# A change to a kernel

A Trainium2 kernel in Tile. Each change is traced through the code before it is run; then its result is given, and at the end why.

## The inputs

From the reference program:

~~~python
D_MODEL = 2048
BATCH = 1
SEQ = 256
DEPTH = 2
HEAD_DIM = 128
N_GROUPS = 4
GROUP_HEADS = (D_MODEL // HEAD_DIM) // N_GROUPS
GROUP_WIDTH = GROUP_HEADS * HEAD_DIM
MIX_WIDTH = N_GROUPS * GROUP_WIDTH
DIFF_HEADS = GROUP_HEADS
DIFF_QK_DIM = HEAD_DIM // 2
CONV_CH = GROUP_WIDTH
CONV_WIDTH = 31
GQA_Q_HEADS = GROUP_HEADS
GQA_KV_HEADS = GROUP_HEADS // 2
NA_HEADS = GROUP_HEADS
NA_KH_MAX = 8
NA_KW = 16
GRID_W = 64
Q_BLOCK = 128
ROPE_THETA = 10000.0
FFN_HIDDEN = ((8 * D_MODEL + 3 * 256 - 1) // (3 * 256)) * 256
EPS = 1e-6
SPLIT_SIZES = (
    DIFF_HEADS * 2 * DIFF_QK_DIM, DIFF_HEADS * 2 * DIFF_QK_DIM, DIFF_HEADS * HEAD_DIM,
    2 * CONV_CH,
    GQA_Q_HEADS * HEAD_DIM, GQA_KV_HEADS * HEAD_DIM, GQA_KV_HEADS * HEAD_DIM,
    NA_HEADS * HEAD_DIM, NA_HEADS * HEAD_DIM, NA_HEADS * HEAD_DIM,
)
IN_COLS = sum(SPLIT_SIZES)
kernel_name = "hybrid_parallel_heads_encoder"
_drawn_inputs = setup_inputs
def setup_inputs(seed: int = 0) -> dict:
    key = jax.random.key(seed)
    ks = jax.random.split(key, 24)
    L, D, F = DEPTH, D_MODEL, FFN_HIDDEN
    f32 = jnp.float32
    def nrm(k, shape, scale):
        return jax.random.normal(k, shape, f32) * scale
    def gain(k, shape):
        return 1.0 + 0.05 * jax.random.normal(k, shape, f32)
    return {
        "x": nrm(ks[0], (BATCH, SEQ, D), 1.0),
        "norm_mix_pre": gain(ks[1], (L, D)),
        "norm_mix_post": gain(ks[2], (L, D)),
        "norm_ffn_pre": gain(ks[3], (L, D)),
        "norm_ffn_post": gain(ks[4], (L, D)),
        "w_in": nrm(ks[5], (L, D, IN_COLS), D ** -0.5),
        "w_out": nrm(ks[6], (L, MIX_WIDTH, D), MIX_WIDTH ** -0.5),
        "diff_lambda": nrm(ks[7], (L, 4, DIFF_QK_DIM), 0.1),
        "diff_subln": gain(ks[8], (L, HEAD_DIM)),
        "conv_dw": nrm(ks[9], (L, CONV_WIDTH, CONV_CH), CONV_WIDTH ** -0.5),
        "conv_dw_b": nrm(ks[10], (L, CONV_CH), 0.02),
        "conv_ln_g": gain(ks[11], (L, CONV_CH)),
        "conv_ln_b": nrm(ks[12], (L, CONV_CH), 0.02),
        "conv_pw": nrm(ks[13], (L, CONV_CH, CONV_CH), CONV_CH ** -0.5),
        "conv_pw_b": nrm(ks[14], (L, CONV_CH), 0.02),
        "gqa_q_norm": gain(ks[15], (L, HEAD_DIM)),
        "gqa_k_norm": gain(ks[16], (L, HEAD_DIM)),
        "na_rpb": nrm(ks[17], (L, NA_HEADS, 2 * NA_KH_MAX - 1, 2 * NA_KW - 1), 0.1),
        "ffn_gate": nrm(ks[18], (L, D, F), D ** -0.5),
        "ffn_up": nrm(ks[19], (L, D, F), D ** -0.5),
        "ffn_down": nrm(ks[20], (L, F, D), F ** -0.5),
    }
def setup_inputs(seed=0):
    import zlib
    import numpy as np
    out = dict(_drawn_inputs(seed))
    spreads = {}
    factors = {'conv_ln_b': 3.811, 'gqa_q_norm': 8.0, 'gqa_k_norm': 8.0, 'na_rpb': 2.898}
    for name, (base, spread) in spreads.items():
        noise = np.random.default_rng([zlib.crc32(name.encode()), seed]).standard_normal(out[name].shape)
        drawn = base * np.exp(spread * noise) if base else spread * noise
        out[name] = __import__('jax').numpy.asarray(drawn.astype(out[name].dtype))
    for name, factor in factors.items():
        out[name] = (out[name] * factor).astype(out[name].dtype)
    return out
~~~

## The kernel

This version passes the check below. Parts that the changes do not touch are left out, as marked.

~~~python
import math
from contextlib import ExitStack
import numpy as np
import concourse.bass as bass
import concourse.tile as tile
from concourse import mybir
from concourse._compat import with_exitstack
from concourse.masks import make_identity
F32 = mybir.dt.float32
F32R = mybir.dt.float32r
AF = mybir.ActivationFunctionType
ALU = mybir.AluOpType
AX = mybir.AxisListType
PSUM = bass.MemoryType.PSUM
DRAM = bass.MemoryType.DRAM
P = 128
L = 2
S = 256
T = S // P
D = 2048
KD = D // P
FF = 5632
NJ = FF // 512
KF = FF // P
EPS = 1e-6
TAPS = 31
PAD = TAPS // 2
GRID = 64
HD = 128
RPB = 15 * 31
SLOTS = 15
NRAW = 3
NSPLIT = 6
CONV_LEAD = 1.5
LATENCY = 0.4
FIRST_X = ((0, 0, 0), (1, 0, 1), (4, 1, 0), (6, 1, 1), (8, 0, 2), (11, 0, 3), (13, 1, 2), (15, 1, 3))
RAMP = 3
FIRST, REGULAR, LAST = [5, 5, 6], [4, 4, 4, 4], [4, 4, 3, 5]
LC_AT = 12
HOP = 0.0
IN_ORDER = "BCADV"
OUT_ORDER = "CBAD"
class Unit:
    def __init__(self, phase, pair, k, raw, half):
        self.phase, self.pair, self.k, self.raw, self.half = phase, pair, k, raw, half
        self.hi = self.lo = None
class Raw:
    def __init__(self, k, parts, gain):
        self.k, self.parts, self.gain = k, parts, gain
        self.tile = None
class Step:
    def __init__(self, phase, pair, tok, unit, banks):
        self.phase, self.pair, self.tok, self.unit, self.banks = phase, pair, tok, unit, banks
        self.first = self.last = self.frees = False
        self.pre = []
class Paced:
    def __init__(self, trunk, engine, name):
        self.trunk, self.engine, self.name = trunk, engine, name
    def __getattr__(self, op):
        f = getattr(self.engine, op)
        def issue(*args, **kw):
            sized = args[:2] if op.startswith("reduce") else args[:1] or [kw["out"]]
            n = max(int(np.prod(x.shape[1:])) for x in sized)
            self.trunk.spend(self.name, op, n, args, kw)
            return f(*args, **kw)
        return issue
class Engines:
    def __init__(self, trunk, nc):
        self.tensor = Paced(trunk, nc.tensor, "PE")
        self.vector = Paced(trunk, nc.vector, "DVE")
        self.scalar = Paced(trunk, nc.scalar, "ACT")
        self.gpsimd = Paced(trunk, nc.gpsimd, "Pool")
        self.sync, self.queue = nc.sync, nc.scalar
class Trunk:
    def __init__(self, ctx, tc, a):
        self.tc, self.a = tc, a
        self.nc = Engines(self, tc.nc)
        self.at = {"PE": 0.0, "ACT": 0.0, "DVE": 0.0, "Pool": 0.0}
        self.until_last, self.last_on = 0.0, None
        self.table = None
        self.made = {}
        pool = lambda name, bufs, **kw: ctx.enter_context(tc.tile_pool(name=name, bufs=bufs, **kw))
        self.cp = pool("consts", 1)
        self.wp = pool("weights", NSPLIT)
        self.sp = pool("slots", SLOTS)
        self.tp = pool("temps", 3)
        self.pacc = pool("acc", 4, space=PSUM)
        self.psc = pool("scores", 2, space=PSUM)
        self.ptp = pool("transposes", 2, space=PSUM)
        self.pd = pool("spill", 1, space=DRAM)
        self.open = {"sc": 0, "tp": 0}
        self.gens = []
        self.units, self.raws, self.steps = [], [], []
        self.next_raw = self.next_split = self.next_lo = 0
        self.conv_work = None
        self.xT = [None] * 4
        self.x = [None] * T
        self.acc = {}
        self.uid = 0
    def name(self, s):
        self.uid += 1
        return f"{s}_{self.uid}"
    def slot(self, shape, dtype=F32, name="slot"):
        return self.sp.tile([P] + shape, dtype, tag="slot", name=self.name(name), padded_shape=None)
    def tmp(self, shape, name="tmp", dtype=F32):
        return self.tp.tile([P] + shape, dtype, tag="tmp", name=self.name(name))
    def small(self, n, name="small"):
        return self.tp.tile([P, n], F32, tag="small", bufs=12, name=self.name(name))
    def bank(self, which, shape=(512,)):
        pool = {"sc": self.psc, "tp": self.ptp}[which]
        return pool.tile([P] + list(shape), F32, tag=which, name=self.name(which))
    def claim(self, which, n=1):
        limit = 2
        while self.open[which] + n > limit:
            yield
        self.open[which] += n
    def free(self, which, n=1):
        self.open[which] -= n
    def spend(self, engine, op, n, args, kw):
        if engine == "PE":
            if op == "transpose":
                cost = 0.107
            else:
                single = args[1].dtype == F32R
                cost = n * (0.00042 if single else 0.00167)
        elif engine == "ACT":
            cost = 0.12 + n / 1200 + (0.09 if not isinstance(kw.get("scale", 1.0), float) else 0.0)
            func = args[2]
            if func in (AF.Exp, AF.Silu, AF.Sigmoid) and func != self.table:
                self.table = func
                cost += 1.3
        elif engine == "DVE":
            cost = (0.13 if op in ("scalar_tensor_tensor", "tensor_scalar") else 0.07) + n / 960
        else:
            cost = 0.7
        at = self.at
        start = max(at[engine], at["PE"])
        if engine != "PE" and self.last_on:
            start = max(start, self.until_last + (HOP if self.last_on != engine else 0.0))
        at[engine] = start + cost
        self.until_last, self.last_on = max(self.until_last, at[engine]), engine
    def mark(self, *key):
        self.made[key] = self.made.get(key, 0) + 1
    def until(self, n, *key):
        while self.made.get(key, 0) < n:
            yield
    def rsqrt(self, out, sums, n, inv):
        nc = self.nc
        m = self.small(n, "ms")
        nc.vector.tensor_scalar(m, sums, inv, EPS, op0=ALU.mult, op1=ALU.add)
        nc.gpsimd.tensor_tensor(out, m, self.mhalf[:, 0:n], op=ALU.pow)
    def split_hi_lo(self, dst, src):
        hi, lo = dst
        self.nc.scalar.activation(hi, src, AF.Copy)
        self.nc.vector.tensor_tensor(lo, src, hi.bitcast(F32), op=ALU.subtract)
    def load(self, r, pieces):
        r.tile = self.wp.tile([P, 2, 1024], F32, tag="raw", bufs=NRAW, name=self.name("raw"))
        off = 0
        for ap, width in r.parts:
            src = ap[r.k * P:(r.k + 2) * P, :].rearrange("(k p) n -> p k n", p=P)
            for i in range(pieces):
                ks = slice(2 * i // pieces, 2 * (i + 1) // pieces)
                self.nc.sync.dma_start(r.tile[:, ks, off:off + width], src[:, ks])
            off += width
    def loads_to(self, n, pieces=1):
        while self.next_raw < min(n, len(self.raws)):
            self.load(self.raws[self.next_raw], pieces)
            self.next_raw += 1
    def split_hi(self, u):
        self.until_last, self.last_on = 0.0, None
        u.hi = self.wp.tile([P, 1024], F32R, tag="hi", name=self.name("whi"))
        w, gain = u.raw.tile[:, u.half, :], u.raw.gain
        if gain is None:
            self.nc.scalar.activation(u.hi, w, AF.Copy)
        else:
            self.nc.scalar.activation(u.hi, w, AF.Copy, scale=gain[:, u.k:u.k + 1])
    def split_lo(self, u):
        self.until_last, self.last_on = 0.0, None
        u.lo = self.wp.tile([P, 1024], F32R, tag="lo", name=self.name("wlo"))
        w, gain, hi = u.raw.tile[:, u.half, :], u.raw.gain, u.hi.bitcast(F32)
        if gain is None:
            self.nc.vector.tensor_tensor(u.lo, w, hi, op=ALU.subtract)
        else:
            self.nc.vector.scalar_tensor_tensor(
                u.lo, w, gain[:, u.k:u.k + 1], hi, op0=ALU.mult, op1=ALU.subtract
            )
    def splits_to(self, n, needed):
        n = min(n, len(self.units))
        while self.next_split < n:
            r = self.next_split // 2
            self.loads_to(r + 1)
            self.split_hi(self.units[self.next_split])
            if self.next_split > self.next_lo:
                self.lo_next()
            self.next_split += 1
        while self.next_lo < min(needed + 1, n):
            self.lo_next()
    def lo_next(self):
        self.split_lo(self.units[self.next_lo])
        self.next_lo += 1
        if self.next_lo % 2 == 0:
            self.loads_to(self.next_lo // 2 + NRAW)
    def plan(self, phase, pair, parts, ks, groups, gain):
        units = []
        for k in ks[::2]:
            r = Raw(k, parts, gain)
            self.raws.append(r)
            units += [Unit(phase, pair, k, r, 0), Unit(phase, pair, k + 1, r, 1)]
        for u in units:
            u.index = len(self.units)
            self.units.append(u)
        assert sum(groups) == len(units)
        at = 0
        for g in groups:
            one_by_one = gain is None and pair == 1 and at + g == len(units)
            for tok in range(T):
                for banks in ((0,), (1,)) if one_by_one else ((0, 1),):
                    for i in range(at, at + g):
                        s = Step(phase, pair, tok, units[i], banks)
                        s.first, s.last = i == 0, i + 1 == len(units)
                        s.frees = tok == T - 1 and 1 in banks
                        self.steps.append(s)
            at += g
    def lhs(self, phase, k, tok):
        kind, l = phase
        c = k // 4
        if kind in ("in", "gu"):
            t, key = self.xT[c], ("x", phase, c, tok)
        elif kind == "out":
            t, key = self.mixT[c], ("mix", l, c)
        else:
            t, key = self.hT[c], ("h", l, c, tok)
        if key not in self.made:
            return None
        return [t[:, i, k % 4, tok * P:(tok + 1) * P] for i in range(2)]
    def products(self, s):
        nc = self.nc
        if s.first:
            for b in range(2):
                self.acc[s.phase, s.pair, s.tok, b] = self.pacc.tile(
                    [P, 512], F32, tag="acc", name=self.name("acc")
                )
        u = s.unit
        xh, xl = self.lhs(s.phase, u.k, s.tok)
        banks = [self.acc[s.phase, s.pair, s.tok, b] for b in range(2)]
        for b in s.banks:
            cs = slice(b * 512, (b + 1) * 512)
            nc.tensor.matmul(banks[b], xh, u.hi[:, cs], start=s.first, stop=False)
            nc.tensor.matmul(banks[b], xh, u.lo[:, cs], start=False, stop=False)
        for b in s.banks:
            nc.tensor.matmul(banks[b], xl, u.hi[:, b * 512:(b + 1) * 512], start=False, stop=s.last)
    def spawn(self, g):
        self.gens.append([g, 0.0])
    def tick(self):
        todo, self.gens = self.gens, []
        kept = []
        for entry in todo:
            g, ready = entry
            if ready <= self.at["PE"]:
                self.until_last, self.last_on = 0.0, None
                try:
                    next(g)
                except StopIteration:
                    continue
                entry[1] = self.until_last + LATENCY if self.until_last else 0.0
            kept.append(entry)
        self.gens = kept + self.gens
    def wait(self):
        self.at["PE"] += 0.2
        self.tick()
        self.fill()
    def fill(self):
        if self.conv_work and self.at["DVE"] < self.at["PE"] + CONV_LEAD:
            if next(self.conv_work, self) is self:
                self.conv_work = None
    def run(self):
        used = 0
        for i, s in enumerate(self.steps):
            for f in s.pre:
                f()
            self.fill()
            self.tick()
            self.splits_to(min(used + NSPLIT, i + RAMP), s.unit.index)
            self.fill()
            while self.lhs(s.phase, s.unit.k, s.tok) is None:
                self.wait()
            self.products(s)
            used += s.frees
            if s.last:
                self.done(s.phase, s.pair, s.tok, s.banks)
        while self.gens:
            self.wait()
    def constants(self):
        nc, a, c = self.nc, self.a, self.cp
        self.ident = c.tile([P, P], F32, name="ident")
        make_identity(nc, self.ident)
        self.mhalf = c.tile([P, 8], F32, name="mhalf")
        nc.vector.memset(self.mhalf, -0.5)
        gains = c.tile([P, 2, L, KD], F32, name="gains")
        nc.sync.dma_start(gains, a["gains"])
        self.gpre = {n: [gains[:, i, l] for l in range(L)] for i, n in enumerate(("in", "gu"))}
        self.rstd = c.tile([P, T], F32, name="rstd")
        self.ssx = c.tile([P, T, 4], F32, name="ssx")
        self.ssm = c.tile([P, T, 4], F32, name="ssm")
    def tables(self):
        t = self.cp.tile([P, 832], F32, name="tables")
        self.nc.sync.dma_start(t, self.a["tables"])
        at = 0
        self.rope = {}
        for n, w in (("cos_a", 64), ("sin_a", 64), ("cos_c", HD), ("sin_c", HD)):
            self.rope[n] = t[:, at:at + T * w].rearrange("p (t w) -> p t w", t=T)
            at += T * w
        self.window = t[:, at:at + GRID]
    def lambdas(self):
        nc, c = self.nc, self.cp
        both = self.slot([2048], F32, "lambda")
        n = L * 2 * 64
        nc.sync.dma_start(both[:, 0:2 * n],
                          self.a["diff_lambda"].rearrange("l a d -> (l a d)").partition_broadcast(P))
        lp = both[:, 0:2 * n].rearrange("p (l a b d) -> p l a b d", l=L, a=2, b=2)
        pr = both[:, 2 * n:3 * n].rearrange("p (l a d) -> p l a d", l=L, a=2)
        sm = self.small(2 * L, "lsum").rearrange("p (l a) -> p l a", l=L)
        self.neg_lam = c.tile([P, L], F32, name="neg_lam")
        yield
        yield
        for l in range(L):
            nc.vector.tensor_tensor(pr[:, l], lp[:, l, :, 0, :], lp[:, l, :, 1, :], op=ALU.mult)
        nc.vector.reduce_sum(sm, pr, axis=AX.X)
        yield
# ... lines 330 to 337 left out
    def lam_init(l):
        return 0.8 - 0.6 * math.exp(-0.3 * l)
    def square_sum(self, src, out, n=(512,), bias=0.0):
        junk = self.tp.tile([P] + list(n), mybir.dt.bfloat16, tag="junk", bufs=2, name=self.name("junk"))
        self.nc.scalar.activation(junk, src, AF.Square, bias=bias, accum_out=out)
    def transpose_x(self, phase, tok, c):
        nc = self.nc
        yield from self.claim("tp")
        if tok == 0:
            self.xT[c] = self.slot([2, 4, S], F32R, "xT")
        b = self.bank("tp", (4, P))
        for i in range(4):
            k = 4 * c + i
            nc.tensor.transpose(b[:, i], self.x[tok][:, k * P:(k + 1) * P], self.ident)
        dst = [self.xT[c][:, i, :, tok * P:(tok + 1) * P] for i in range(2)]
        self.split_hi_lo(dst, b)
        self.mark("x", phase, c, tok)
        yield
        self.free("tp")
    def x_stats(self, tok):
        for c in range(4):
            self.square_sum(self.x[tok][:, c * 512:(c + 1) * 512], self.ssx[:, tok, c:c + 1])
    def x_rstd(self, tok):
        m = self.small(1, "xs")
        self.nc.vector.reduce_sum(m, self.ssx[:, tok], axis=AX.X)
        self.rsqrt(self.rstd[:, tok:tok + 1], m, 1, 1.0 / D)
    def start(self):
        for tok in range(T):
            self.x[tok] = self.slot([D], F32, "x")
        self.load_x(0, 0)
        self.loads_to(1, 2)
        self.load_x(0, 1)
        self.loads_to(3)
        for c in range(2):
            self.load_x(1, c)
    def load_x(self, tok, c):
        self.nc.sync.dma_start(self.x[tok][:, c * 1024:(c + 1) * 1024],
                               self.a["x"][tok * P:(tok + 1) * P, c * 1024:(c + 1) * 1024])
    def first_x(self):
        def stats(tok):
            self.x_stats(tok)
            yield
            self.x_rstd(tok)
        for at, tok, c in FIRST_X:
            self.steps[at].pre.append(lambda tok=tok, c=c: self.spawn(self.transpose_x(("in", 0), tok, c)))
        for tok in range(T):
            self.steps[14 + 4 * tok].pre.append(lambda tok=tok: self.spawn(stats(tok)))
    def post_banks(self, phase, pair, tok, banks):
        nc = self.nc
        if tok == 0 and 0 in banks:
            self.mg[pair] = self.slot([T, 1024], F32, "mg")
        for b, o in zip(banks, banks[::-1]):
            at = 2 * pair + b
            self.square_sum(self.acc[phase, pair, tok, b], self.ssm[:, tok, at:at + 1])
            nc.vector.tensor_tensor(
                self.mg[pair][:, tok, o * 512:(o + 1) * 512], self.acc[phase, pair, tok, o],
                self.gpost[:, pair * 1024 + o * 512:pair * 1024 + (o + 1) * 512], op=ALU.mult,
            )
        yield
    def post(self, phase, tok, last):
        nc = self.nc
        m, r = self.small(1, "ps"), self.small(1, "pr")
        nc.vector.reduce_sum(m, self.ssm[:, tok], axis=AX.X)
        self.rsqrt(r, m, 1, 1.0 / D)
        def new_x(c):
            cs = slice(c * 512, (c + 1) * 512)
            nc.vector.scalar_tensor_tensor(
                self.x[tok][:, cs], self.mg[c // 2][:, tok, (c % 2) * 512:(c % 2 + 1) * 512], r,
                self.x[tok][:, cs], op0=ALU.mult, op1=ALU.add,
            )
        rows = slice(tok * P, (tok + 1) * P)
        if last:
            for c in range(4):
                new_x(c)
                nc.sync.dma_start(self.a["out"][rows, c * 512:(c + 1) * 512],
                                  self.x[tok][:, c * 512:(c + 1) * 512])
            return
        yield
        new_x(0)
        new_x(1)
        then = ("gu", phase[1]) if phase[0] == "out" else ("in", phase[1] + 1)
        for c in range(4):
            yield
            self.spawn(self.transpose_x(then, tok, c))
            if c + 2 < 4:
                new_x(c + 2)
        self.x_stats(tok)
        nc.sync.dma_start(self.xd[rows, :], self.x[tok])
        yield
        self.x_rstd(tok)
    def ffn_half(self, phase, j, tok):
        nc = self.nc
        gate, up = (self.acc[phase, j, tok, b] for b in range(2))
        h = self.tmp([512], "h")
        r = self.rstd[:, tok:tok + 1]
        nc.scalar.activation(h, gate, AF.Silu, scale=r)
        nc.vector.scalar_tensor_tensor(h, up, r, h, op0=ALU.mult, op1=ALU.mult)
        yield
        yield from self.claim("tp")
        b = self.bank("tp", (4, P))
        for i in range(4):
            nc.tensor.transpose(b[:, i], h[:, i * P:(i + 1) * P], self.ident)
        yield
        if tok == 0:
            self.hT[j] = self.slot([2, 4, S], F32R, "hT")
        self.split_hi_lo([self.hT[j][:, i, :, tok * P:(tok + 1) * P] for i in range(2)], b)
        self.mark("h", phase[1], j, tok)
        yield
        self.free("tp")
    def layer_consts(self, l):
        nc, a = self.nc, self.a
        lc = self.slot([2048], F32, "lc")
        v = self.v = {}
        self.l = l
        at = 0
        def part(n, shape):
            nonlocal at
            w = int(np.prod(shape))
            t = lc[:, at:at + w]
            at += w
            if len(shape) > 1:
                names = "abc"[:len(shape)]
                t = t.rearrange(f"p ({' '.join(names)}) -> p {' '.join(names)}", **dict(zip(names, shape)))
            v[n] = t
            return t
        for n in ("gqa_q_norm", "gqa_k_norm", "diff_subln"):
            part(n, (HD,))
        nc.sync.dma_start(lc[:, 0:at], a["heads"][l].partition_broadcast(P))
        first = at
        part("dw", (4, TAPS))
        for n in ("conv_dw_b", "conv_ln_g", "conv_ln_b", "conv_pw_b"):
            part(n, (4,))
        nc.sync.dma_start(lc[:, first:at], a["conv"][l])
        yield
        yield
        nc.vector.tensor_scalar(part("subln", (HD,)), v["diff_subln"], 1.0 - self.lam_init(l), None,
                                op0=ALU.mult)
        for n in ("q", "k"):
            g = v[f"gqa_{n}_norm"]
            cg, sg = part(f"cos_{n}", (T, HD)), part(f"sin_{n}", (T, HD))
            nc.vector.tensor_tensor(cg, self.rope["cos_c"], g.unsqueeze(1).to_broadcast([P, T, HD]),
                                    op=ALU.mult)
            gv = g.rearrange("p (b h w) -> p b h w", b=2, h=2)
            s4 = self.rope["sin_c"].rearrange("p t (b h w) -> p t b h w", b=2, h=2)
            o4 = sg.rearrange("p t (b h w) -> p t b h w", b=2, h=2)
            for h in range(2):
                for t in range(T):
                    nc.vector.tensor_tensor(o4[:, t, :, h], s4[:, t, :, h], gv[:, :, 1 - h], op=ALU.mult)
# ... lines 486 to 498 left out
    def mask_bias(self):
        nc = self.nc
        b = self.bias.rearrange("p h t r w -> p (h t r) w")
        nc.vector.tensor_tensor(b, b, self.window.unsqueeze(1).to_broadcast([P, 32, GRID]), op=ALU.min)
    def glu(self, phase, pair, tok):
# ... lines 504 to 522 left out
        self.free("tp")
        self.mark("u", phase)
        if tok == T - 1:
            yield from self.until(T, "u", phase)
            yield
            yield from self.conv()
    def conv(self):
        nc, v = self.nc, self.v
        work = self.slot([2, 4, S], F32, "conv")
        acc, aux = work[:, 0], work[:, 1]
        self.conv_work = self.taps(acc)
        while self.conv_work:
            yield
        yield
        pw = self.slot([4, 512], F32, "pw")
        nc.sync.dma_start(pw, self.a["conv_pw"][self.l].rearrange("(c p) n -> p c n", p=P))
        for t in range(T):
            ts = slice(t * P, (t + 1) * P)
            self.spawn(self.conv_norm(t, acc[:, :, ts], aux[:, :, ts]))
            yield
            yield
        yield from self.until(T, "conv", self.l)
        self.mixT[1] = self.slot([2, 4, S], F32R, "mixB")
        for o in range(4):
            yield from self.claim("tp")
# ... lines 548 to 550 left out
            yield
            hi, lo = self.mixT[1][:, 0, o], self.mixT[1][:, 1, o]
            pb = v["conv_pw_b"][:, o:o + 1]
            nc.scalar.activation(hi, b, AF.Identity, bias=pb)
            nc.vector.scalar_tensor_tensor(lo, b, pb, hi.bitcast(F32), op0=ALU.add, op1=ALU.subtract)
            yield
            self.free("tp")
        self.mark("mix", self.l, 1)
    def taps(self, acc):
        nc, v = self.nc, self.v
        self.until_last, self.last_on = 0.0, None
        for j in range(TAPS):
            for c in range(4):
                src, w = self.uT[:, c, j:j + S], v["dw"][:, c, j:j + 1]
                if j == 0:
                    nc.vector.tensor_scalar(acc[:, c], src, w, v["conv_dw_b"][:, c:c + 1],
                                            op0=ALU.mult, op1=ALU.add)
                else:
                    nc.vector.scalar_tensor_tensor(acc[:, c], src, w, acc[:, c],
                                                   op0=ALU.mult, op1=ALU.add)
                if self.at["DVE"] >= self.at["PE"] + CONV_LEAD:
                    yield
                    self.until_last, self.last_on = 0.0, None
    def conv_norm(self, t, y, dst):
        nc, v = self.nc, self.v
        yield from self.claim("tp")
        b = self.bank("tp", (4, P))
        for c in range(4):
            nc.tensor.transpose(b[:, c], y[:, c], self.ident)
        yield
        mu, ss, rs = self.small(1, "mu"), self.small(1, "ss"), self.small(1, "rs")
        nc.scalar.activation(y, b, AF.Copy, accum_out=mu)
        yield
        self.free("tp")
        nc.vector.tensor_scalar(mu, mu, -1.0 / 512, None, op0=ALU.mult)
        self.square_sum(y, ss, bias=mu, n=(4, P))
        yield
        self.rsqrt(rs, ss, 1, 1.0 / 512)
        yield
        nc.vector.tensor_scalar(y, y, mu, rs, op0=ALU.add, op1=ALU.mult)
        yield
        yield from self.claim("tp")
        b = self.bank("tp", (4, P))
        for c in range(4):
            nc.tensor.transpose(b[:, c], y[:, c], self.ident)
        yield
        for c in range(4):
            nc.scalar.activation(dst[:, c], b[:, c], AF.Silu, scale=v["conv_ln_g"][:, c:c + 1],
                                 bias=v["conv_ln_b"][:, c:c + 1])
        yield
        self.free("tp")
        self.mark("conv", self.l)
    def rope_a(self, phase, pair, tok):
        nc = self.nc
        if tok == 0:
            self.rotA = self.slot([T, 2, 512], F32, "rotA")
        for b in range(2):
            nc.scalar.activation(self.rotA[:, tok, b], self.acc[phase, pair, tok, b], AF.Copy,
                                 scale=self.rstd[:, tok:tok + 1])
        yield
        cos = self.rope["cos_a"][:, tok].unsqueeze(1).to_broadcast([P, 8, 64])
# ... lines 612 to 624 left out
        if tok == T - 1:
            yield from self.until(T, "a", phase)
            yield from self.attn_a()
    def heads_transposed(self, dst, src, n):
        nc = self.nc
        for tok in range(T):
            yield from self.claim("tp")
            b = self.bank("tp", (4, P))
            for h in range(n):
                nc.tensor.transpose(b[:, h], src(tok)[:, h * P:(h + 1) * P], self.ident)
            yield
            nc.scalar.activation(dst[:, 0:n, tok * P:(tok + 1) * P], b[:, 0:n], AF.Copy)
            yield
            self.free("tp")
    def exps(self, p, src, nm, sm, scale):
        for t in range(T):
            self.nc.scalar.activation(p[:, t], src[:, t], AF.Exp, bias=nm[:, t:t + 1], scale=scale,
                                      accum_out=sm[:, t:t + 1])
    def probs_transposed(self, p, dst):
        nc = self.nc
        yield from self.claim("tp")
        b = self.bank("tp", (T, S))
        for t in range(T):
            for c in range(T):
                nc.tensor.transpose(b[:, c, t * P:(t + 1) * P], p[:, t, c * P:(c + 1) * P], self.ident)
        yield
        nc.scalar.activation(dst, b, AF.Copy)
        yield
        self.free("tp")
    def attn_a(self):
        qk = self.slot([2, 4, S], F32, "qkA")
        for i in range(2):
            yield from self.heads_transposed(qk[:, i], lambda t: self.rotA[:, t, i], 4)
        self.ptA = self.slot([4, T, S], F32, "ptA")
        work = self.slot([2, 2, T, S], F32, "workA")
        for h in range(4):
            yield from self.until(h - 1, "done_a", self.l)
            self.spawn(self.head_a(h, qk, work[:, h % 2]))
            yield
# ... lines 664 to 666 left out
        banks = [self.bank("sc", (T, S)) for _ in range(2)]
# ... lines 668 to 708 left out
        for n, at, heads in (("q", 0, 4), ("k", 4, 2)):
# ... lines 710 to 728 left out
    def attn_c(self):
        qk = self.slot([6, S], F32, "qkC")
        yield from self.heads_transposed(qk[:, 0:4], lambda t: self.rotC[:, t, 0:512], 4)
        yield from self.heads_transposed(qk[:, 4:6], lambda t: self.rotC[:, t, 512:768], 2)
        self.mixT[2] = self.slot([2, 4, S], F32R, "mixC")
        work = self.slot([2, 2, T, S], F32, "workC")
        for h in range(4):
            yield from self.until(h - 1, "mix_c", self.l)
            self.spawn(self.head_c(h, qk, work[:, h % 2]))
            yield
    def softmax(self, p, src, scale):
        nc = self.nc
        mx, sm = self.small(T, "mx"), self.small(T, "sm")
        nc.vector.reduce_max(mx, src, axis=AX.X)
        nc.vector.tensor_scalar(mx, mx, -scale, None, op0=ALU.mult)
        self.exps(p, src, mx, sm, scale)
        yield
        nc.vector.reciprocal(sm, sm)
        for t in range(T):
            nc.scalar.activation(p[:, t], p[:, t], AF.Copy, scale=sm[:, t:t + 1])
    def values(self, dst, h, v, pt):
        nc = self.nc
        yield from self.claim("tp")
        b = self.bank("tp", (S,))
        for c in range(T):
            nc.tensor.matmul(b, v(c), pt[:, c], start=c == 0, stop=c == T - 1)
        yield
        self.split_hi_lo([dst[:, i, h] for i in range(2)], b)
        yield
        self.free("tp")
# ... lines 759 to 774 left out
        at = 768 + (h // 2) * HD
# ... lines 776 to 779 left out
    def evac_d(self, phase, pair, tok):
        nc = self.nc
        if tok == 0:
            self.rotD = self.slot([T, 2, 512], F32, "rotD")
        for b in range(2):
            nc.scalar.activation(self.rotD[:, tok, b], self.acc[phase, pair, tok, b], AF.Copy,
                                 scale=self.rstd[:, tok:tok + 1])
        self.mark("d", phase)
        if tok == T - 1:
            yield from self.until(T, "d", phase)
            yield
            yield from self.attn_d()
    def attn_d(self):
        qk = self.slot([2, 4, S], F32, "qkD")
        for i in range(2):
            yield from self.heads_transposed(qk[:, i], lambda t: self.rotD[:, t, i], 4)
        self.ptD = self.slot([4, T, S], F32, "ptD")
        work = self.slot([2, 2, T, S], F32, "workD")
        for h in range(4):
            yield from self.until(h - 1, "done_d", self.l)
            self.spawn(self.head_d(h, qk, work[:, h % 2]))
            yield
# ... lines 802 to 833 left out
    def out_d(self):
        yield from self.until(1, "done_d", self.l)
        self.mixT[3] = self.slot([2, 4, S], F32R, "mixD")
        for h in range(4):
            yield from self.until(h + 1, "done_d", self.l)
            yield from self.values(self.mixT[3], h, lambda c: self.vAD[:, c, 1, h * HD:(h + 1) * HD],
                                   self.ptD[:, h])
        self.mark("mix", self.l, 3)
    def out_a(self):
        nc, v = self.nc, self.v
        yield from self.until(4, "done_a", self.l)
        self.mixT[0] = self.slot([2, 4, S], F32R, "mixA")
        for t in range(T):
            yield from self.claim("sc")
# ... lines 848 to 854 left out
            for h in range(4):
                self.square_sum(b[:, h], ss[:, h:h + 1], (HD,))
            self.rsqrt(rs, ss, 4, 1.0 / HD)
            o = self.tmp([4, HD], "oA")
            for h in range(4):
                nc.vector.scalar_tensor_tensor(o[:, h], b[:, h], rs[:, h:h + 1], v["subln"],
                                               op0=ALU.mult, op1=ALU.mult)
            yield
            self.free("sc")
            yield
            yield from self.claim("tp")
            b = self.bank("tp", (4, P))
            for h in range(4):
                nc.tensor.transpose(b[:, h], o[:, h], self.ident)
            yield
            self.split_hi_lo([self.mixT[0][:, i, :, t * P:(t + 1) * P] for i in range(2)], b)
            yield
            self.free("tp")
        self.mark("mix", self.l, 0)
    def done(self, phase, pair, tok, banks):
        kind, l = phase
        last = tok == T - 1
        if kind == "in":
            after = {"A": self.rope_a, "B": self.glu, "C": self.norm_c, "D": self.evac_d, "V": self.evac_v}
            self.spawn(after[IN_ORDER[pair]](phase, pair, tok))
        elif kind == "gu":
            self.spawn(self.ffn_half(phase, pair, tok))
        else:
            g = self.post_banks(phase, pair, tok, banks)
            if pair == 0 or banks == (0,):
                self.spawn(g)
            else:
                next(g)
                self.spawn(self.post(phase, tok, kind == "down" and l == L - 1))
    def build(self):
        nc, a = self.nc, self.a
        self.mixT, self.hT, self.mg = [None] * 4, [None] * NJ, [None] * 2
        self.xd = self.pd.tile([S, D], F32, name="x_spill")
        self.constants()
        for l in range(L):
            w = a["w_in"][l]
            parts = {"A": [(w[:, 0:1024], 1024)], "B": [(w[:, 1536:2560], 1024)],
                     "C": [(w[:, 2560:3584], 1024)], "D": [(w[:, 3584:4608], 1024)],
                     "V": [(w[:, 1024:1536], 512), (w[:, 4608:5120], 512)]}
            n0 = len(self.steps)
            for i, g in enumerate(IN_ORDER):
                self.plan(("in", l), i, parts[g], list(range(KD)), FIRST if i == 0 else REGULAR,
                          self.gpre["in"][l])
            self.steps[n0 + LC_AT].pre += [lambda l=l: self.spawn(self.layer_consts(l))]
            if l == 0:
                self.steps[n0 + 8].pre += [self.tables]
                self.steps[n0 + 44].pre += [lambda: self.spawn(self.lambdas())]
            self.steps[n0 + 108].pre += [lambda l=l: self.load_bias(l)]
            self.steps[n0 + 120].pre += [self.mask_bias]
            w = a["w_out"][l]
            n0 = len(self.steps)
            order = [4 * "ABCD".index(g) + i for g in OUT_ORDER for i in range(4)]
            for i in range(2):
                self.plan(("out", l), i, [(w[:, i * 1024:(i + 1) * 1024], 1024)],
                          order if i == 0 else list(range(KD)), REGULAR if i == 0 else LAST, None)
            self.steps[n0 + 2].pre += [lambda l=l: self.load_post("norm_mix_post", l)]
            self.steps[n0 + 36].pre += [lambda l=l: self.reload_x(a["x"] if l == 0 else self.xd)]
            n0 = len(self.steps)
            for j in range(NJ):
                cs = slice(j * 512, (j + 1) * 512)
                self.plan(("gu", l), j, [(a["ffn_gate"][l][:, cs], 512), (a["ffn_up"][l][:, cs], 512)],
                          list(range(KD)), FIRST if j == 0 else REGULAR, self.gpre["gu"][l])
            w = a["ffn_down"][l]
            n0 = len(self.steps)
            for i in range(2):
                self.plan(("down", l), i, [(w[:, i * 1024:(i + 1) * 1024], 1024)], list(range(KF)),
                          REGULAR[:1] * 7 + REGULAR if i == 0 else REGULAR[:1] * 7 + LAST, None)
            self.steps[n0 + 40].pre += [lambda l=l: self.load_post("norm_ffn_post", l)]
            self.steps[n0 + 140].pre += [lambda: self.reload_x(self.xd)]
        self.start()
        self.first_x()
        self.run()
    def load_post(self, n, l):
        self.gpost = self.slot([D], F32, "gpost")
        self.nc.sync.dma_start(self.gpost, self.a[n][l].partition_broadcast(P))
    def reload_x(self, src):
        for tok in range(T):
            self.x[tok] = self.slot([D], F32, "x")
            self.nc.sync.dma_start(self.x[tok], src[tok * P:(tok + 1) * P, :])
@with_exitstack
def trunk_kernel(ctx: ExitStack, tc: tile.TileContext, a):
    t = Trunk(ctx, tc, a)
    with tc.manual_schedule():
        t.build()
def shape_tables():
    f = np.float32
    def angles(pos, d):
        inv = np.power(f(10000.0), -np.arange(0, d, 2, dtype=f) / f(d)).astype(f)
        return (pos.astype(f)[:, None] * inv[None, :]).astype(f)
    def table(ang):
        c, s = np.cos(ang.astype(np.float64)), np.sin(ang.astype(np.float64))
        return np.concatenate([c, c], 1).astype(f), np.concatenate([-s, s], 1).astype(f)
    t = np.arange(S)
    rows, cols = table(angles(t // GRID, 64)), table(angles(t % GRID, 64))
# ... lines 954 to 962 left out
def by_partition(x, n):
    return x.reshape(*x.shape[:-1], n, P).swapaxes(-1, -2)
def kernel(**inputs):
# ... lines 966 to 980 left out
    for n, v in arrays.items():
        fed[f"in_{n}_dram"] = v
        aps[n] = nc.dram_tensor(f"in_{n}_dram", v.shape, mybir.dt.from_np(v.dtype), kind="ExternalInput").ap()
    aps["out"] = nc.dram_tensor("out_0_dram", (S, D), F32, kind="ExternalOutput").ap()
# ... lines 985 to 989 left out
~~~

## The check

Each version is built for the chip and then run in the instruction-level simulator with its race detector on. The run must end, and the outputs must be finite and agree with the reference within bounds. A version can fail by a data race, a semaphore race, a deadlock, NaN or inf, wrong values, a read of memory that it has not written, or a refusal by the build. The simulator fills memory that was never written with NaN and refuses most reads of bytes that still belong to an earlier tile. Tile gives a tile its slot at its first write; tiles of one tag take their slots in the order in which the code first writes them, while other ready work may be reordered; a deadlock over slots is found when the kernel is built.

## Change 1, to the kernel above

~~~diff
--- before.py
+++ after.py
@@ -31,15 +31,14 @@
 SLOTS = 15
 NRAW = 3
 NSPLIT = 6
-CONV_LEAD = 1.5
-LATENCY = 0.4
-FIRST_X = ((0, 0, 0), (1, 0, 1), (4, 1, 0), (6, 1, 1), (8, 0, 2), (11, 0, 3), (13, 1, 2), (15, 1, 3))
 RAMP = 3
-FIRST, REGULAR, LAST = [5, 5, 6], [4, 4, 4, 4], [4, 4, 3, 5]
+CONV_LEAD = 1.8
+LATENCY = 0.5
 LC_AT = 12
-HOP = 0.0
-IN_ORDER = "BCADV"
-OUT_ORDER = "CBAD"
+STATS_AT = 20
+IN_ORDER, OUT_ORDER = "BCADV", "CBAD"
+START, FIRST, REGULAR, LAST = [2, 2, 4, 4, 4], [5, 5, 6], [4, 4, 4, 4], [4, 4, 3, 5]
+FIRST_X = ((0, 0, 0), (1, 1, 0), (6, 0, 1), (10, 1, 1), (13, 0, 2), (17, 1, 2), (21, 0, 3), (25, 1, 3))
 class Unit:
     def __init__(self, phase, pair, k, raw, half):
         self.phase, self.pair, self.k, self.raw, self.half = phase, pair, k, raw, half
@@ -76,7 +75,7 @@
         self.tc, self.a = tc, a
         self.nc = Engines(self, tc.nc)
         self.at = {"PE": 0.0, "ACT": 0.0, "DVE": 0.0, "Pool": 0.0}
-        self.until_last, self.last_on = 0.0, None
+        self.chain = 0.0
         self.table = None
         self.made = {}
         pool = lambda name, bufs, **kw: ctx.enter_context(tc.tile_pool(name=name, bufs=bufs, **kw))
@@ -101,7 +100,7 @@
         self.uid += 1
         return f"{s}_{self.uid}"
     def slot(self, shape, dtype=F32, name="slot"):
-        return self.sp.tile([P] + shape, dtype, tag="slot", name=self.name(name), padded_shape=None)
+        return self.sp.tile([P] + shape, dtype, tag="slot", name=self.name(name))
     def tmp(self, shape, name="tmp", dtype=F32):
         return self.tp.tile([P] + shape, dtype, tag="tmp", name=self.name(name))
     def small(self, n, name="small"):
@@ -134,11 +133,8 @@
         else:
             cost = 0.7
         at = self.at
-        start = max(at[engine], at["PE"])
-        if engine != "PE" and self.last_on:
-            start = max(start, self.until_last + (HOP if self.last_on != engine else 0.0))
-        at[engine] = start + cost
-        self.until_last, self.last_on = max(self.until_last, at[engine]), engine
+        at[engine] = max(at[engine], at["PE"], 0.0 if engine == "PE" else self.chain) + cost
+        self.chain = max(self.chain, at[engine])
     def mark(self, *key):
         self.made[key] = self.made.get(key, 0) + 1
     def until(self, n, *key):
@@ -153,21 +149,26 @@
         hi, lo = dst
         self.nc.scalar.activation(hi, src, AF.Copy)
         self.nc.vector.tensor_tensor(lo, src, hi.bitcast(F32), op=ALU.subtract)
-    def load(self, r, pieces):
+    def load(self, r, between):
         r.tile = self.wp.tile([P, 2, 1024], F32, tag="raw", bufs=NRAW, name=self.name("raw"))
         off = 0
         for ap, width in r.parts:
             src = ap[r.k * P:(r.k + 2) * P, :].rearrange("(k p) n -> p k n", p=P)
-            for i in range(pieces):
-                ks = slice(2 * i // pieces, 2 * (i + 1) // pieces)
-                self.nc.sync.dma_start(r.tile[:, ks, off:off + width], src[:, ks])
+            dst = r.tile[:, :, off:off + width]
+            if between:
+                self.nc.sync.dma_start(dst[:, 0:1], src[:, 0:1])
+                for f in between:
+                    f()
+                self.nc.sync.dma_start(dst[:, 1:2], src[:, 1:2])
+            else:
+                self.nc.sync.dma_start(dst, src)
             off += width
-    def loads_to(self, n, pieces=1):
+    def loads_to(self, n, between=()):
         while self.next_raw < min(n, len(self.raws)):
-            self.load(self.raws[self.next_raw], pieces)
+            self.load(self.raws[self.next_raw], between)
             self.next_raw += 1
     def split_hi(self, u):
-        self.until_last, self.last_on = 0.0, None
+        self.chain = 0.0
         u.hi = self.wp.tile([P, 1024], F32R, tag="hi", name=self.name("whi"))
         w, gain = u.raw.tile[:, u.half, :], u.raw.gain
         if gain is None:
@@ -175,7 +176,7 @@
         else:
             self.nc.scalar.activation(u.hi, w, AF.Copy, scale=gain[:, u.k:u.k + 1])
     def split_lo(self, u):
-        self.until_last, self.last_on = 0.0, None
+        self.chain = 0.0
         u.lo = self.wp.tile([P, 1024], F32R, tag="lo", name=self.name("wlo"))
         w, gain, hi = u.raw.tile[:, u.half, :], u.raw.gain, u.hi.bitcast(F32)
         if gain is None:
@@ -257,12 +258,12 @@
         for entry in todo:
             g, ready = entry
             if ready <= self.at["PE"]:
-                self.until_last, self.last_on = 0.0, None
+                self.chain = 0.0
                 try:
                     next(g)
                 except StopIteration:
                     continue
-                entry[1] = self.until_last + LATENCY if self.until_last else 0.0
+                entry[1] = self.chain + LATENCY if self.chain else 0.0
             kept.append(entry)
         self.gens = kept + self.gens
     def wait(self):
@@ -297,7 +298,7 @@
         self.mhalf = c.tile([P, 8], F32, name="mhalf")
         nc.vector.memset(self.mhalf, -0.5)
         gains = c.tile([P, 2, L, KD], F32, name="gains")
-        nc.sync.dma_start(gains, a["gains"])
+        nc.queue.dma_start(gains, a["gains"])
         self.gpre = {n: [gains[:, i, l] for l in range(L)] for i, n in enumerate(("in", "gu"))}
         self.rstd = c.tile([P, T], F32, name="rstd")
         self.ssx = c.tile([P, T, 4], F32, name="ssx")
@@ -357,52 +358,59 @@
     def x_stats(self, tok):
         for c in range(4):
             self.square_sum(self.x[tok][:, c * 512:(c + 1) * 512], self.ssx[:, tok, c:c + 1])
-    def x_rstd(self, tok):
+    def x_rstd(self, phase, tok):
         m = self.small(1, "xs")
         self.nc.vector.reduce_sum(m, self.ssx[:, tok], axis=AX.X)
         self.rsqrt(self.rstd[:, tok:tok + 1], m, 1, 1.0 / D)
+        self.mark("rstd", phase, tok)
     def start(self):
         for tok in range(T):
             self.x[tok] = self.slot([D], F32, "x")
-        self.load_x(0, 0)
-        self.loads_to(1, 2)
-        self.load_x(0, 1)
+        self.load_x(0, 0, 1)
+        self.loads_to(1, [lambda: self.load_x(1, 0, 1)])
+        self.loads_to(2)
+        for tok in range(T):
+            self.load_x(tok, 1, 1)
         self.loads_to(3)
-        for c in range(2):
-            self.load_x(1, c)
-    def load_x(self, tok, c):
-        self.nc.sync.dma_start(self.x[tok][:, c * 1024:(c + 1) * 1024],
-                               self.a["x"][tok * P:(tok + 1) * P, c * 1024:(c + 1) * 1024])
+        for tok in range(T):
+            self.load_x(tok, 2, 2)
+    def load_x(self, tok, c, n):
+        rows, cs = slice(tok * P, (tok + 1) * P), slice(c * 512, (c + n) * 512)
+        self.nc.sync.dma_start(self.x[tok][:, cs], self.a["x"][rows, cs])
     def first_x(self):
         def stats(tok):
             self.x_stats(tok)
             yield
-            self.x_rstd(tok)
+            self.x_rstd(("in", 0), tok)
         for at, tok, c in FIRST_X:
             self.steps[at].pre.append(lambda tok=tok, c=c: self.spawn(self.transpose_x(("in", 0), tok, c)))
         for tok in range(T):
-            self.steps[14 + 4 * tok].pre.append(lambda tok=tok: self.spawn(stats(tok)))
+            self.steps[STATS_AT + 2 * tok].pre.append(lambda tok=tok: self.spawn(stats(tok)))
+    def squares(self, phase, pair, tok, b):
+        at = 2 * pair + b
+        self.square_sum(self.acc[phase, pair, tok, b], self.ssm[:, tok, at:at + 1])
+    def gained(self, phase, pair, tok, b):
+        if (phase, pair) not in self.mg:
+            self.mg[phase, pair] = self.slot([T, 1024], F32, "mg")
+        cs = slice(pair * 1024 + b * 512, pair * 1024 + (b + 1) * 512)
+        self.nc.vector.tensor_tensor(self.mg[phase, pair][:, tok, b * 512:(b + 1) * 512],
+                                     self.acc[phase, pair, tok, b], self.gpost[:, cs], op=ALU.mult)
     def post_banks(self, phase, pair, tok, banks):
-        nc = self.nc
-        if tok == 0 and 0 in banks:
-            self.mg[pair] = self.slot([T, 1024], F32, "mg")
-        for b, o in zip(banks, banks[::-1]):
-            at = 2 * pair + b
-            self.square_sum(self.acc[phase, pair, tok, b], self.ssm[:, tok, at:at + 1])
-            nc.vector.tensor_tensor(
-                self.mg[pair][:, tok, o * 512:(o + 1) * 512], self.acc[phase, pair, tok, o],
-                self.gpost[:, pair * 1024 + o * 512:pair * 1024 + (o + 1) * 512], op=ALU.mult,
-            )
+        for b in banks:
+            self.squares(phase, pair, tok, b)
+            self.gained(phase, pair, tok, banks[-1] - b + banks[0])
         yield
     def post(self, phase, tok, last):
         nc = self.nc
+        self.squares(phase, 1, tok, 1)
         m, r = self.small(1, "ps"), self.small(1, "pr")
         nc.vector.reduce_sum(m, self.ssm[:, tok], axis=AX.X)
         self.rsqrt(r, m, 1, 1.0 / D)
+        self.gained(phase, 1, tok, 1)
         def new_x(c):
             cs = slice(c * 512, (c + 1) * 512)
             nc.vector.scalar_tensor_tensor(
-                self.x[tok][:, cs], self.mg[c // 2][:, tok, (c % 2) * 512:(c % 2 + 1) * 512], r,
+                self.x[tok][:, cs], self.mg[phase, c // 2][:, tok, (c % 2) * 512:(c % 2 + 1) * 512], r,
                 self.x[tok][:, cs], op0=ALU.mult, op1=ALU.add,
             )
         rows = slice(tok * P, (tok + 1) * P)
@@ -424,7 +432,7 @@
         self.x_stats(tok)
         nc.sync.dma_start(self.xd[rows, :], self.x[tok])
         yield
-        self.x_rstd(tok)
+        self.x_rstd(then, tok)
     def ffn_half(self, phase, j, tok):
         nc = self.nc
         gate, up = (self.acc[phase, j, tok, b] for b in range(2))
@@ -558,7 +566,7 @@
         self.mark("mix", self.l, 1)
     def taps(self, acc):
         nc, v = self.nc, self.v
-        self.until_last, self.last_on = 0.0, None
+        self.chain = 0.0
         for j in range(TAPS):
             for c in range(4):
                 src, w = self.uT[:, c, j:j + S], v["dw"][:, c, j:j + 1]
@@ -570,7 +578,7 @@
                                                    op0=ALU.mult, op1=ALU.add)
                 if self.at["DVE"] >= self.at["PE"] + CONV_LEAD:
                     yield
-                    self.until_last, self.last_on = 0.0, None
+                    self.chain = 0.0
     def conv_norm(self, t, y, dst):
         nc, v = self.nc, self.v
         yield from self.claim("tp")
@@ -871,24 +879,23 @@
             yield
             self.free("tp")
         self.mark("mix", self.l, 0)
+    def with_rstd(self, phase, tok, g):
+        yield from self.until(1, "rstd", phase, tok)
+        yield from g
     def done(self, phase, pair, tok, banks):
         kind, l = phase
-        last = tok == T - 1
         if kind == "in":
             after = {"A": self.rope_a, "B": self.glu, "C": self.norm_c, "D": self.evac_d, "V": self.evac_v}
-            self.spawn(after[IN_ORDER[pair]](phase, pair, tok))
+            self.spawn(self.with_rstd(phase, tok, after[IN_ORDER[pair]](phase, pair, tok)))
         elif kind == "gu":
-            self.spawn(self.ffn_half(phase, pair, tok))
+            self.spawn(self.with_rstd(phase, tok, self.ffn_half(phase, pair, tok)))
+        elif banks == (1,):
+            self.spawn(self.post(phase, tok, kind == "down" and l == L - 1))
         else:
-            g = self.post_banks(phase, pair, tok, banks)
-            if pair == 0 or banks == (0,):
-                self.spawn(g)
-            else:
-                next(g)
-                self.spawn(self.post(phase, tok, kind == "down" and l == L - 1))
+            self.spawn(self.post_banks(phase, pair, tok, banks))
     def build(self):
         nc, a = self.nc, self.a
-        self.mixT, self.hT, self.mg = [None] * 4, [None] * NJ, [None] * 2
+        self.mixT, self.hT, self.mg = [None] * 4, [None] * NJ, {}
         self.xd = self.pd.tile([S, D], F32, name="x_spill")
         self.constants()
         for l in range(L):
@@ -898,7 +905,7 @@
                      "V": [(w[:, 1024:1536], 512), (w[:, 4608:5120], 512)]}
             n0 = len(self.steps)
             for i, g in enumerate(IN_ORDER):
-                self.plan(("in", l), i, parts[g], list(range(KD)), FIRST if i == 0 else REGULAR,
+                self.plan(("in", l), i, parts[g], list(range(KD)), (FIRST if l else START) if i == 0 else REGULAR,
                           self.gpre["in"][l])
             self.steps[n0 + LC_AT].pre += [lambda l=l: self.spawn(self.layer_consts(l))]
             if l == 0:
~~~

### Trace

1. The diff, in order.
 - Constants: LATENCY 0.4 to 0.5, CONV_LEAD 1.5 to 1.8, HOP gone, new START and STATS_AT, new FIRST_X.
 - `until_last`/`last_on` become `chain`: the cost model only.
 - `slot` drops `padded_shape=None`: tag "slot", 15 buffers.
 - `load`/`loads_to` take `between`: tag "raw", 3 buffers.
 - The gains DMA goes to `nc.queue`.
 - `x_rstd` gains a mark. `start` and `load_x` use 512-column chunks.
 - `squares` and `gained` are factored out, and `mg` becomes a dict keyed by phase and pair.
 - `post` does its own bank 1 work. `done` wraps consumers in `with_rstd` and spawns `post`.
 - The first plan of layer 0 uses START.

2. Cost model. The old start was max(at[engine], at[PE]), and also `until_last + HOP` when a non-PE op followed another. HOP was 0.0, and `until_last` was 0.0 exactly when `last_on` was None. The new line takes the max with `self.chain`, or 0.0 for PE, and every reset sets 0.0. The two are numerically equal. Emission order therefore moves only through the two constants, the new start and the spawned `post`.

3. Loads at start. `load_x(0,0,1)` writes x0 columns 0:512. `loads_to(1, [...])` loads raw 0. Group B has one part, so `between` runs once: half 0, then x1 columns 0:512, then half 1. `dst[:, 0:1]` and `src[:, 0:1]` are both [128,1,1024]. Then come raw 1, columns 512:1024 of both tokens, raw 2, and columns 1024:2048 of both. Every byte of x0 and x1 is written, and `x_stats` reads only those. The first writes of the two slots are in order x0, x1. Three raw tiles fill three buffers. Raw 3 is loaded when `next_lo` reaches 2, after hi 0, hi 1, lo 0 and lo 1 are emitted. That holds at step 0: hi0, hi1, lo0, hi2, lo1, load.

4. Gains. `self.queue` is the raw `nc.scalar`. The Trainium skill's DMA page says that a DMA issued from ACT is hardware-generated and that its completion is not FIFO with others. Readers are `split_hi` and `split_lo` through the tile, so the wait is generated from the tile's write, not from queue order.

5. START. 2+2+4+4+4 = 16 meets the assert, and the plan still has 32 steps, so offsets such as `n0 + 44` hold. Steps: tok0 0-1, tok1 2-3, tok0 4-5, tok1 6-7, tok0 8-11, tok1 12-15, tok0 16-19, tok1 20-23, tok0 24-27, tok1 28-31. Chunks are needed at 0, 2, 8, 12, 16, 20, 24, 28 and spawned at 0, 1, 6, 10, 13, 17, 21, 25. A late one is met by the `lhs(...) is None` loop. For each chunk tok 0 is spawned first, so `self.xT[c]` exists before tok 1 writes its part.

6. Weight buffers under START. Step 5 uses unit 3 with `used` = 2, so n = min(8, 8) = 8. Step 8 uses unit 4 with `used` = 4, n = min(10, 11) = 10. Step 24 uses unit 12 with `used` = 12. Splits never exceed `used + 6`, so a seventh hi or lo tile always follows the last product of the one it replaces. No circular wait.

7. Could `with_rstd` hold back an accumulator read until a later product needs its bank? The "acc" tag has 4 tiles, and pair 1 reopens tok0's two at step 32 and tok1's at step 36. Stats start at step 20. A step costs six times 0.215, about 1.29 us. Four squares cost about 2.2 us and LATENCY 0.5, so tok 0 resumes near step 23. Tok 1 starts at 22 behind about two hi splits and resumes near 26. Both marks precede the ends at 27 and 31. `until` does not yield when its count is met, so `glu` runs in the first tick, as before.

8. The same question for later phases. Keys: `mark("rstd", phase, tok)` is called with `then`, either ("gu", l) or ("in", l+1), and those are the phases given to `done`. In `post`, `x_stats` is emitted in the same resume that spawns the chunk 3 transpose, and the next resume does `x_rstd`. With FIRST = [5,5,6], tok1's chunk 3 is required at step 28, while tok1's banks are needed again at step 36. About 2.7 us plus a small ACT backlog must fit into eight steps, about 10 us. It fits. The guard also stops a reader from being emitted ahead of its `rstd` write.

9. Is `rstd`, a single buffer, overwritten too early? Its readers in "in" feed `mixT`, which "out" needs before `post`. Those in "gu" feed `hT`, needed by "down". Every old reader is emitted before the new write.

10. Bank pairing. For banks (0,1): b=0 squares 0 and gains 1-0+0 = 1; b=1 squares 1 and gains 0. For (0,): both are 0. Bank (1,) is handled in `post` by `squares(phase,1,tok,1)` and `gained(phase,1,tok,1)`. All four `ssm` columns are written before `reduce_sum`: `post_banks` for (0,) was spawned five steps earlier with ready time 0.0. All four mg halves precede `new_x`.

11. The bank 1 work of tok1, now in the spawned `post`, runs one tick later, at the first tick of "gu". Could its bank be wanted sooner? The next phase opens tok0's accumulators at step 0 and tok1's at step 5. The reads of `acc[...,1,1]` come before the first yield in `post`, thus at step 0. No cycle. After the last phase, `while self.gens` drains it.

12. `mg` as a dict: keys differ per phase, the tile is made on the first `gained` of the pair, and tok 1 finds it. References to old tiles remain. `self.acc` also keeps every accumulator under a phase key while cycling through 4 buffers, so a kept Python reference does not hold a slot.

13. Slot occupancy. At the start: 2 x, 4 xT, 1 lc = 7 of 15. The x tiles now live to about step 26, before `glu` output begins. In the attention stretch the order depends on LATENCY and CONV_LEAD, and glu, norm_c, evac_v, head_a, head_c and head_d are partly left out. The peak cannot be formed from printed lines. The shift is 0.1 us per resume, and conv runs somewhat further ahead, which frees its slots sooner. No printed line shows a sixteenth live tile; this remains the residual risk. Tile sizes are unchanged, so space does not grow.

14. Weighing. No certain fault was found. The riskiest new access is the delayed accumulator read under `with_rstd`, closed by the marks from `self.x_rstd(("in", 0), tok)` and `self.x_rstd(then, tok)`, emitted before the banks are reopened. A slot deadlock from shifted pacing is possible but unsupported by the printed code. The forecast is that the version passes.

Verdict before the run: it passes the check (chance of passing: 83 in 100).

### Result

The version passed the check.

## Why change 1 passed

A near version read memory that it had not written, or went out of bounds:

~~~text
RuntimeError: Attempt to read data for sbuf tensor rstd_90 (id: 9) accessed memory that's uninitialized
~~~

From that version to this one:

~~~diff
--- before.py
+++ after.py
@@ -36,4 +36,5 @@
 LATENCY = 0.5
 LC_AT = 12
+STATS_AT = 20
 IN_ORDER, OUT_ORDER = "BCADV", "CBAD"
 START, FIRST, REGULAR, LAST = [2, 2, 4, 4, 4], [5, 5, 6], [4, 4, 4, 4], [4, 4, 3, 5]
@@ -358,8 +359,9 @@
         for c in range(4):
             self.square_sum(self.x[tok][:, c * 512:(c + 1) * 512], self.ssx[:, tok, c:c + 1])
-    def x_rstd(self, tok):
+    def x_rstd(self, phase, tok):
         m = self.small(1, "xs")
         self.nc.vector.reduce_sum(m, self.ssx[:, tok], axis=AX.X)
         self.rsqrt(self.rstd[:, tok:tok + 1], m, 1, 1.0 / D)
+        self.mark("rstd", phase, tok)
     def start(self):
         for tok in range(T):
@@ -380,9 +382,9 @@
             self.x_stats(tok)
             yield
-            self.x_rstd(tok)
+            self.x_rstd(("in", 0), tok)
         for at, tok, c in FIRST_X:
             self.steps[at].pre.append(lambda tok=tok, c=c: self.spawn(self.transpose_x(("in", 0), tok, c)))
         for tok in range(T):
-            self.steps[28 + 4 * tok].pre.append(lambda tok=tok: self.spawn(stats(tok)))
+            self.steps[STATS_AT + 2 * tok].pre.append(lambda tok=tok: self.spawn(stats(tok)))
     def squares(self, phase, pair, tok, b):
         at = 2 * pair + b
@@ -431,5 +433,5 @@
         nc.sync.dma_start(self.xd[rows, :], self.x[tok])
         yield
-        self.x_rstd(tok)
+        self.x_rstd(then, tok)
     def ffn_half(self, phase, j, tok):
         nc = self.nc
@@ -878,17 +880,18 @@
             self.free("tp")
         self.mark("mix", self.l, 0)
+    def with_rstd(self, phase, tok, g):
+        yield from self.until(1, "rstd", phase, tok)
+        yield from g
     def done(self, phase, pair, tok, banks):
         kind, l = phase
-        last = tok == T - 1
         if kind == "in":
             after = {"A": self.rope_a, "B": self.glu, "C": self.norm_c, "D": self.evac_d, "V": self.evac_v}
-            self.spawn(after[IN_ORDER[pair]](phase, pair, tok))
+            self.spawn(self.with_rstd(phase, tok, after[IN_ORDER[pair]](phase, pair, tok)))
         elif kind == "gu":
-            self.spawn(self.ffn_half(phase, pair, tok))
+            self.spawn(self.with_rstd(phase, tok, self.ffn_half(phase, pair, tok)))
+        elif banks == (1,):
+            self.spawn(self.post(phase, tok, kind == "down" and l == L - 1))
         else:
-            if banks == (1,):
-                self.spawn(self.post(phase, tok, kind == "down" and l == L - 1))
-            else:
-                self.spawn(self.post_banks(phase, pair, tok, banks))
+            self.spawn(self.post_banks(phase, pair, tok, banks))
     def build(self):
         nc, a = self.nc, self.a
~~~

The easiest break is the first consumer of `rstd` in ("in", 0). Under START, pair 0's last products for token 0 are at step 27. `done` then spawns `glu`, first in `IN_ORDER`.

The near version spawned `stats(0)` from `self.steps[28 + 4 * tok]`. At step 28's tick `glu` stood ahead of `stats(0)`. That generator yields between `x_stats` and `x_rstd`, and its four squares (about 2.2 us) plus LATENCY 0.5 take roughly two 1.29 us steps. So `rstd[:, 0:1]` was not yet written when `glu` could read it, and the message names uninitialized `rstd_90`. The reader is likely `glu`, whose body is partly left out.

The rule, from the code and the message: emission order decides which write a read can depend on, and a write emitted later cannot feed it.

Here STATS_AT moves the statistics to steps 20 and 22. The line that guarantees the order is `yield from self.until(1, "rstd", phase, tok)`, met only by the mark that follows `rsqrt`. The phase in the key makes each later phase wait for its own value, where a stale `rstd` would raise no uninitialized read.

The early start also lets consumers leave before steps 32 and 36 reopen the four accumulators.

On a chip. No chip run of this version is shown, and a pass in the simulator leaves that open.

The trace in hindsight. The forecast was right. Step 7 decided it, with step 8 for the later phases; the pass is consistent with both estimates but does not measure them.

Step 2 is false in "Emission order therefore moves only through the two constants, the new start and the spawned `post`": `with_rstd` can also hold back every "in" and "gu" consumer, as step 7 itself treats.

The other counts hold when redone: START's step ranges, the split limits 8 and 10, 1.29 us per step, chunk 3 for token 1 at step 28 under FIRST, and five steps between the banks.

Step 13 rested on left-out attention lines; the run settles its slot doubt for this build. Step 9 also leans on left-out readers in "in". Step 7's resume steps are estimates, not an emission trace.

To carry over. When a change moves a producer within a hand-ordered stream of generators, compare the step that emits its last write with the tick in which each consumer first resumes. Look for a guard keyed by phase and token, since a reused buffer would otherwise supply the previous phase's value.
